# A change to a kernel

A Trainium2 kernel in Tile for eight cores. Each change is traced through the code before it is run; then its result is given, and at the end why.

## The inputs

From the reference program:

~~~python
D_MODEL = 1024
BATCH = 1
SEQ = 256
DEPTH = 2
HEAD_DIM = 64
ROPE_DIM = 16
ROPE_THETA = 500000.0
GRID_W = 64
NA_HEADS = 8
NA_WIN_R = 8
NA_WIN_C = 16
NA_QCOL_BLOCK = 16
NA_KCOL_SPAN = 32
DIFF_HEADS = 4
DIFF_V_DIM = 128
DIFF_Q_BLOCK = 128
DIL_PATTERNS = ((128, 1), (512, 4), (2048, 16))
DIL_HEADS_PER_GROUP = 4
DIL_HEADS = 12
DIL_Q_BLOCK = 64
A_W = 512
B_QK_W = 512
B_V_W = 512
C_W = 768
C_OUT_W = 256
N_BRANCH = 3
IN_W = 3 * A_W + 2 * B_QK_W + B_V_W + 3 * C_W + N_BRANCH * D_MODEL
N_GROUPS = 4
EXPERTS_PER_GROUP = 4
N_EXPERTS = 16
TOP_K = 2
D_FF_EXPERT = D_MODEL // 2
NORM_EPS = 1e-6
SUBLN_EPS = 1e-5
NEG_INF = -1e30
kernel_name = 'hybrid_na_diff_dilated_hmoe_encoder'
_drawn_inputs = setup_float32
def setup_float32(seed: int = 0) -> dict:
    key = jax.random.key(0)
    ks = jax.random.split(key, 22)
    L = DEPTH
    def nrm(k, shape, scale):
        return jax.random.normal(k, shape, jnp.float32) * scale
    return {
        'x': nrm(ks[0], (BATCH, SEQ, D_MODEL), 1.0),
        'w_in': nrm(ks[1], (L, D_MODEL, IN_W), D_MODEL ** -0.5),
        'na_rpb': nrm(ks[2], (L, NA_HEADS, 2 * NA_WIN_R - 1, 2 * NA_WIN_C - 1), 0.02),
        'lam_q1': nrm(ks[3], (L, HEAD_DIM), 0.1),
        'lam_k1': nrm(ks[4], (L, HEAD_DIM), 0.1),
        'lam_q2': nrm(ks[5], (L, HEAD_DIM), 0.1),
        'lam_k2': nrm(ks[6], (L, HEAD_DIM), 0.1),
        'diff_subln': 1.0 + nrm(ks[7], (L, DIFF_V_DIM), 0.01),
        'w_pa': nrm(ks[8], (L, A_W, D_MODEL), A_W ** -0.5),
        'w_pb': nrm(ks[9], (L, B_V_W, D_MODEL), B_V_W ** -0.5),
        'w_pc': nrm(ks[10], (L, C_OUT_W, D_MODEL), C_OUT_W ** -0.5),
        'w_o': nrm(ks[11], (L, D_MODEL, D_MODEL), D_MODEL ** -0.5),
        'norm_mix': 1.0 + nrm(ks[12], (L, D_MODEL), 0.01),
        'norm_ffn': 1.0 + nrm(ks[13], (L, D_MODEL), 0.01),
        'router_group_w': nrm(ks[14], (L, D_MODEL, N_GROUPS), D_MODEL ** -0.5),
        'router_group_b': nrm(ks[15], (L, N_GROUPS), 0.01),
        'router_expert_w': nrm(ks[16], (L, D_MODEL, N_EXPERTS), D_MODEL ** -0.5),
        'router_expert_b': nrm(ks[17], (L, N_EXPERTS), 0.01),
        'w1': nrm(ks[18], (L, N_EXPERTS, D_MODEL, D_FF_EXPERT), D_MODEL ** -0.5),
        'w3': nrm(ks[19], (L, N_EXPERTS, D_MODEL, D_FF_EXPERT), D_MODEL ** -0.5),
        'w2': nrm(ks[20], (L, N_EXPERTS, D_FF_EXPERT, D_MODEL), D_FF_EXPERT ** -0.5),
        'norm_final': 1.0 + nrm(ks[21], (D_MODEL,), 0.01),
    }
def setup_float32(seed=0):
    import zlib
    import numpy as np
    out = dict(_drawn_inputs(seed))
    spreads = {}
    factors = {'na_rpb': 31.501,
     'diff_subln': 15.612,
     'router_group_b': 17.129,
     'router_expert_b': 23.678,
     'norm_final': 29.992,
     'norm_ffn': 4.941}
    for name, (base, spread) in spreads.items():
        noise = np.random.default_rng([zlib.crc32(name.encode()), seed]).standard_normal(out[name].shape)
        drawn = base * np.exp(spread * noise) if base else spread * noise
        out[name] = __import__('jax').numpy.asarray(drawn.astype(out[name].dtype))
    for name, factor in factors.items():
        out[name] = (out[name] * factor).astype(out[name].dtype)
    return out
def setup_inputs():
    return {k: jnp.asarray(v).astype(jnp.bfloat16) for k, v in setup_float32(0).items()}
~~~

## The kernel

This version passes the check below. Parts that the changes do not touch are left out, as marked.

~~~python
import math
import numpy as np
import concourse.bass as bass
from concourse import mybir
F32 = mybir.dt.float32
BF = mybir.dt.bfloat16
F16 = mybir.dt.float16
ACT = mybir.ActivationFunctionType
ALU = mybir.AluOpType
AX = mybir.AxisListType
G8 = [list(range(8))]
ALL = ("core_a", "core_b", "hbm")
NEG = -1e30
# ... lines 14 to 26 left out
def _tables():
# ... lines 28 to 37 left out
    C = np.concatenate([C64, C64], 0)
    S = np.concatenate([S64, S64], 0)
    CS = np.stack([C, S], 1).astype(np.float16)
# ... lines 41 to 44 left out
    R = np.zeros((128, 128), np.float32)
    R[:64, :64] = R64
    R[64:, 64:] = R64
    I = np.eye(128, dtype=np.float32)
    RI = np.stack([R, I], 1).astype(np.float16)
# ... lines 50 to 53 left out
    FI = _bf(np.stack([flip, I], 1))
# ... lines 55 to 58 left out
    maskA = np.tile(m, (2, 8))
    maskA = _bf(maskA)
    mc = np.zeros((2, 128, 3, 256), np.float32)
# ... lines 62 to 67 left out
    mc = _bf(mc.reshape(2 * 128, 768))
    sel = np.zeros((128, 16), np.float32)
    for r in range(8):
        for p in range(16):
            sel[r * 16 + p, p] = 1.0
# ... lines 73 to 82 stand in the diff
    d_ri = nc.inline_tensor(RIn, name="cst_ri")
    d_fi = nc.inline_tensor(FIn, name="cst_fi")
# ... lines 85 to 90 stand in the diff
    pid_pl = pool.partition_id()
    pid_v = dve.partition_id()
    from contextlib import ExitStack
    es = ExitStack()
    with es:
        cp = es.enter_context(tc.sbuf_pool(name="cst", bufs=1))
        wp = es.enter_context(tc.sbuf_pool(name="wts", bufs=1))
        sb = es.enter_context(tc.sbuf_pool(name="sb", bufs=1))
        p2 = es.enter_context(tc.psum_pool(name="ps2", bufs=1))
        pp = es.enter_context(tc.psum_pool(name="ps", bufs=6))
        def psum(shape, dt=F32):
# ... lines 102 to 110 stand in the diff
        act.dma_start(out=fi[:], in_=d_fi[:])
        rot, id16 = ri[:, 0, :], ri[:, 1, :]
        flip, idb = fi[:, 0, :], fi[:, 1, :]
        id32 = cp.tile([128, 128], F32, name="id32")
        ones_b = cp.tile([128, 128], BF, name="ones_b")
        pool.memset(ones_b[:], 1.0)
        ones_f = cp.tile([128, 128], F32, name="ones_f")
        pool.memset(ones_f[:], 1.0)
        rot32 = cp.tile([128, 128], F32, name="rot32")
        pool.tensor_copy(out=rot32[:], in_=rot)
# ... lines 121 to 135 stand in the diff
            wac = wp.tile([128, 8, 3, 256], BF, tag="wac", name="wac")
            wb = wp.tile([128, 8, 3, 128], BF, tag="wb", name="wb")
            v = w_in[l].rearrange("(k p) c -> p k c", p=128)
            for s in (1, 0, 2):
                sp.dma_start(out=wb[:, :, s, :], in_=v[:, :, bass.ds(1536 + s * 512 + (pid_sp // 2) * 128, 128)])
# ... lines 141 to 151 left out
        def load_post(l):
# ... lines 153 to 158 left out
            wo = wp.tile([128, 8, 1024], BF, tag="wo", name="wo")
            for q in range(4):
                sp.dma_start(out=wo[:, 2 * q:2 * q + 2, :], in_=ins["w_o"][l].rearrange("(k p) c -> p k c", p=128)[:, 2 * q:2 * q + 2, :])
            W["p", l] = (wpa, wpb, wpc, wo)
        def load_moe(l):
            r = []
# ... lines 165 to 171 stand in the diff
                    sp.dma_start(out=w3[:, s], in_=ins["w3"][l, e].rearrange("(k p) f -> p k f", p=128)[:, s])
                for h in range(2):
                    s = slice(2 * h, 2 * h + 2)
                    sp.dma_start(out=w2[:, s], in_=ins["w2"][l, e].rearrange("(k p) f -> p k f", p=128)[:, s])
# ... lines 176 to 192 stand in the diff
        for c in range(2):
            for b in range(2):
                pool.tensor_copy(out=tX[:, c, b, :], in_=cs[:, c, :])
                pool.tensor_copy(out=tY[0:64, c, b, :], in_=cs[0:64, c, :])
# ... lines 197 to 199 left out
        biasA, lamt, subg, rw, rb = [], [], [], [], []
        for l in range(2):
            braw = cp.tile([128, 2, 256], BF, name=f"braw{l}")
            for rq in range(4):
# ... lines 204 to 210 stand in the diff
            biasA.append(bm)
# ... lines 212 to 218 stand in the diff
            ls = cp.tile([128, 2], F32, name=f"ls{l}")
            dve.reduce_sum(out=ls[:], in_=lp[:], axis=AX.X)
            le = cp.tile([128, 2], F32, name=f"le{l}")
            act.activation(out=le[:], in_=ls[:], func=ACT.Exp)
            nl = cp.tile([128, 1], F32, name=f"nl{l}")
# ... lines 224 to 254 stand in the diff
        act.activation(out=xln[:], in_=xss[:], func=ACT.Ln, scale=1.0 / 1024, bias=eps[:, 0:1])
# ... lines 256 to 300 stand in the diff
                cc.wait_inc(cc.sems[0], inc, acquire=[dst])
        def gather_xn(xn):
            t = sb.tile([128, 8, 2, 8, 2, 16], F16, tag="xnT", name="xnT")
            bcast(t[:].rearrange("d R h k i p -> d R (h k i p)"), xn[:].rearrange("d h k t -> d (h k t)"), repeat="R d f -> S d R f")
            n = sb.tile([128, 2, 8, 256], F16, name="xnN")
# ... lines 306 to 317 stand in the diff
            sA = psum([128, 2, 256])
            pe.matmul(sA[:].rearrange("p a b -> p (a b)"), lhsT=flip, rhs=biasA[l][:], start=True, stop=False, skip_group_check=True)
            sC = p2.tile([128, 4, 256], F32, name="sC")
            pe.matmul(sC[:, 0:2, :].rearrange("p a b -> p (a b)"), lhsT=idb, rhs=maskC[:, 0:512], start=True, stop=False, skip_group_check=True)
            pe.matmul(sC[:, 2, :], lhsT=idb, rhs=maskC[:, 512:768], start=True, stop=False, skip_group_check=True)
            def proj(out, wsl, moving, prec=2):
                for k in range(8):
                    for h in range(prec):
                        pe.matmul(out, lhsT=wsl(k), rhs=moving(h, k), start=(k == 0 and h == 0), stop=(k == 7 and h == prec - 1), skip_group_check=True)
            allx = lambda h, k: xnN[:, h, k, :]
            halfx = lambda h, k: xq[:, h, k, :]
            def rope(ps, tab, n, dt=F16):
                x16 = sb.tile([128, n], dt, tag=f"rx{n}{dt}", name="x16")
                act.copy(out=x16[:], in_=ps)
                pr = psum([128, n])
# ... lines 333 to 366 left out
            for i in range(2):
                pv = psum([128, 384])
                for k in range(8):
                    for h in range(2):
                        st = xnN[:, h, k, i * 128:(i + 1) * 128]
# ... lines 372 to 387 left out
            def softmax(s, n, w, nm, dt=F16):
                mx = sb.tile([128, n], F32, name=f"mx{nm}")
                if isinstance(s, list):
                    for j in range(n):
                        dve.reduce_max(out=mx[:, j:j + 1], in_=s[j], axis=AX.X)
                else:
                    dve.reduce_max(out=mx[:], in_=s, axis=AX.X)
# ... lines 395 to 401 stand in the diff
                rc = sb.tile([128, n], F32, name=f"rc{nm}")
                dve.reciprocal(out=rc[:], in_=sm[:])
                return P, rc
            def diag(col, nm, dt=F16):
# ... lines 406 to 459 left out
            for j in range(6):
                g, kb = (0, 2, 1)[j // 2], j % 2
# ... lines 462 to 470 left out
            for b in range(3):
                pg = psum([128, 256])
# ... lines 473 to 478 left out
            wpa, wpb, wpc, wo = W["p", l]
            mparts = []
            yBv = yBg[:].rearrange("p (j h) c t -> p j h c t", h=2)
            yCv = yCg[:].rearrange("p (j h) t -> p j (h t)", h=2)
            for b, (wt, yv, n) in enumerate(((wpa, lambda j: yAg[:, j, :], 8), (wpb, lambda j: yBv[:, j // 2, :, j % 2, :], 8), (wpc, lambda j: yCv[:, j, :], 4))):
# ... lines 484 to 495 stand in the diff
            mgv = mg[:].rearrange("c S h i p -> c h i S p")
            act.copy(out=mgv[:, 0], in_=m3v)
# ... lines 498 to 616 stand in the diff
~~~

## The check

Each version is built for the chip and then run in the instruction-level simulator with its race detector on. The run must end, and the outputs must be finite and agree with the reference within bounds. A version can fail by a data race, a semaphore race, a deadlock, NaN or inf, wrong values, a read of memory that it has not written, or a refusal by the build. The simulator fills memory that was never written with NaN and refuses most reads of bytes that still belong to an earlier tile. Tile gives a tile its slot at its first write; tiles of one tag take their slots in the order in which the code first writes them, while other ready work may be reordered; a deadlock over slots is found when the kernel is built.

## Change 1, to the kernel above

~~~diff
--- before.py
+++ after.py
@@ -73,10 +73,15 @@
     selw = np.zeros((128, 2, 32), np.float32)
     selw[:, 0, 0:16] = sel
     selw[:, 1, 16:32] = sel
-    return CS, RI, FI, maskA, mc, selw.astype(np.float16)
+    tri = np.triu(np.ones((128, 128), np.float32), 1)
+    iota = np.tile(np.arange(256, dtype=np.float32), (128, 1))
+    blk = np.zeros((128, 128), np.float32)
+    for a in range(128):
+        blk[a, a % 32::32] = 1.0 / 1024
+    return CS, RI, FI, maskA, mc, selw.astype(np.float16), tri.astype(np.float16), iota, blk
 def kernel(tc, ins, outs):
     nc = tc.nc
-    CSn, RIn, FIn, maskAn, mcn, seln = _tables()
+    CSn, RIn, FIn, maskAn, mcn, seln, trin, iotan, blkn = _tables()
     d_cs = nc.inline_tensor(CSn, name="cst_cs")
     d_csh = nc.inline_tensor(
         np.ascontiguousarray(CSn.reshape(128, 2, 2, 128).transpose(2, 0, 1, 3).reshape(256, 2, 128)), name="cst_csh")
@@ -85,6 +90,9 @@
     d_ma = nc.inline_tensor(maskAn, name="cst_ma")
     d_mc = nc.inline_tensor(mcn, name="cst_mc")
     d_sel = nc.inline_tensor(seln, name="cst_sel")
+    d_tri = nc.inline_tensor(trin, name="cst_tri")
+    d_iota = nc.inline_tensor(iotan, name="cst_iota")
+    d_blk = nc.inline_tensor(blkn, name="cst_blk")
     d_i32 = nc.inline_tensor(np.eye(128, dtype=np.float32), name="cst_i32")
     sp, pool, act, dve, pe = nc.sync, nc.gpsimd, nc.scalar, nc.vector, nc.tensor
     pid_sp = sp.partition_id()
@@ -102,9 +110,10 @@
             return pp.tile(shape, dt, tag="b1", name="b1")
         x_tok = sb.tile([128, 2, 1024], BF, tag="xq", name="x_tok")
         act.dma_start(out=x_tok[:], in_=ins["x"][0].rearrange("(i p) d -> p i d", p=128))
-        x_own = sb.tile([32, 1024], BF, tag="fo", name="x_own")
-        for i in range(2):
-            pool.dma_start(out=x_own[i * 16:(i + 1) * 16, :], in_=ins["x"][0, bass.ds(i * 128 + pid_pl * 16, 16), :])
+        x_own = cp.tile([128, 256], BF, name="x_own")
+        for q in range(4):
+            for i in range(2):
+                pool.dma_start(out=x_own[q * 32 + i * 16:q * 32 + i * 16 + 16, :], in_=ins["x"][0, bass.ds(i * 128 + pid_pl * 16, 16), q * 256:(q + 1) * 256])
         ri = cp.tile([128, 2, 128], F16, name="ri")
         act.dma_start(out=ri[:], in_=d_ri[:])
         fi = cp.tile([128, 2, 128], BF, name="fi")
@@ -121,15 +130,20 @@
         eps = cp.tile([128, 2], F32, name="eps")
         pool.memset(eps[:, 0:1], 1e-6)
         pool.memset(eps[:, 1:2], -0.5)
-        gmix, gffn = [], []
-        for nm, lst in (("norm_mix", gmix), ("norm_ffn", gffn)):
-            for l in range(2):
-                gb = cp.tile([128, 8], BF, name=f"{nm}b{l}")
-                with nc.allow_non_contiguous_dma(reason="small"):
-                    act.dma_start(out=gb[:], in_=ins[nm][l].rearrange("(k p) -> p k", p=128))
-                gf = cp.tile([128, 8], F32, name=f"{nm}f{l}")
-                pool.tensor_copy(out=gf[:], in_=gb[:])
-                lst.append(gf)
+        g0b = cp.tile([128, 8], BF, name="g0b")
+        with nc.allow_non_contiguous_dma(reason="small"):
+            act.dma_start(out=g0b[:], in_=ins["norm_mix"][0].rearrange("(k p) -> p k", p=128))
+        g0 = cp.tile([128, 8], F32, name="g0")
+        pool.tensor_copy(out=g0[:], in_=g0b[:])
+        cs = cp.tile([128, 2, 256], F16, name="cs")
+        act.dma_start(out=cs[:], in_=d_cs[:])
+        act.dma_start(out=id32[:], in_=d_i32[:])
+        maskA = cp.tile([128, 512], BF, name="maskA")
+        act.dma_start(out=maskA[:], in_=d_ma[:])
+        maskC = cp.tile([128, 768], BF, name="maskC")
+        csh = cp.tile([128, 2, 128], F16, name="csh")
+        pool.dma_start(out=maskC[:], in_=d_mc[bass.ds((pid_pl % 2) * 128, 128), :])
+        pool.dma_start(out=csh[:], in_=d_csh[bass.ds((pid_pl % 2) * 128, 128), :, :])
         w_in = ins["w_in"]
         W = {}
         def load_att(l):
@@ -165,7 +179,7 @@
             for e in range(2):
                 w1 = wp.tile([128, 8, 512], BF, tag="w1", bufs=2, name="w1")
                 w3 = wp.tile([128, 8, 512], BF, tag="w3", bufs=2, name="w3")
-                w2 = wp.tile([128, 4, 1024], BF, tag="w2", name="w2")
+                w2 = wp.tile([128, 4, 1024], BF, tag="w2", bufs=2, name="w2")
                 for h in range(2):
                     s = slice(4 * h, 4 * h + 4)
                     sp.dma_start(out=w1[:, s], in_=ins["w1"][l, e].rearrange("(k p) f -> p k f", p=128)[:, s])
@@ -176,17 +190,11 @@
                 r.append((w1, w3, w2))
             W["m", l] = r
         load_att(0)
-        cs = cp.tile([128, 2, 256], F16, name="cs")
-        act.dma_start(out=cs[:], in_=d_cs[:])
-        maskA = cp.tile([128, 512], BF, name="maskA")
-        act.dma_start(out=maskA[:], in_=d_ma[:])
-        maskC = cp.tile([128, 768], BF, name="maskC")
-        csh = cp.tile([128, 2, 128], F16, name="csh")
-        pool.dma_start(out=maskC[:], in_=d_mc[bass.ds((pid_pl % 2) * 128, 128), :])
-        pool.dma_start(out=csh[:], in_=d_csh[bass.ds((pid_pl % 2) * 128, 128), :, :])
         selw = cp.tile([128, 2, 32], F16, name="selw")
-        act.dma_start(out=selw[:], in_=d_sel[:])
-        act.dma_start(out=id32[:], in_=d_i32[:])
+        tri = cp.tile([128, 128], F16, name="tri")
+        iota = cp.tile([128, 256], F32, name="iota")
+        blk = cp.tile([128, 128], F32, name="blk")
+        gmix1, gffn = None, []
         tX = cp.tile([128, 2, 2, 256], F16, name="tX")
         tY = cp.tile([128, 2, 2, 256], F16, name="tY")
         tZ = cp.tile([128, 2, 2, 128], F16, name="tZ")
@@ -204,7 +212,7 @@
                 base = ins["na_rpb"][l, 0]
                 src = bass.AP(base.tensor, l * 465 + (7 - rq) * 31 + 15 - 63, [[1, 64], [31, 4], [1, 64]])
                 with nc.allow_non_contiguous_dma(reason="toeplitz"):
-                    act.dma_start(out=braw[(rq % 2) * 64:(rq % 2) * 64 + 64, rq // 2, :].rearrange("p (a b) -> p a b", a=4), in_=src)
+                    sp.dma_start(out=braw[(rq % 2) * 64:(rq % 2) * 64 + 64, rq // 2, :].rearrange("p (a b) -> p a b", a=4), in_=src)
             bm = cp.tile([128, 512], BF, name=f"biasA{l}")
             dve.scalar_tensor_tensor(out=bm[:], in0=braw[:].rearrange("p a b -> p (a b)"), scalar=8.0, in1=maskA[:],
                                      op0=ALU.mult, op1=ALU.add)
@@ -212,7 +220,7 @@
             lam_init = 0.8 - 0.6 * math.exp(-0.3 * l)
             lv = cp.tile([128, 4, 64], BF, name=f"lv{l}")
             for j, nm in enumerate(("lam_q1", "lam_k1", "lam_q2", "lam_k2")):
-                act.dma_start(out=lv[:, j, :], in_=ins[nm][l:l + 1, :].partition_broadcast(128) if False else ins[nm][l].partition_broadcast(128))
+                sp.dma_start(out=lv[:, j, :], in_=ins[nm][l].partition_broadcast(128))
             lp = cp.tile([128, 2, 64], F32, name=f"lp{l}")
             lvv = lv[:].rearrange("p (a b) d -> p a b d", b=2)
             dve.tensor_tensor(out=lp[:], in0=lvv[:, :, 0, :], in1=lvv[:, :, 1, :], op=ALU.mult)
@@ -224,31 +232,43 @@
             dve.scalar_tensor_tensor(out=nl[:], in0=le[:, 1:2], scalar=-lam_init, in1=le[:, 0:1], op0=ALU.add, op1=ALU.subtract)
             lamt.append(nl)
             sgb = cp.tile([128, 128], BF, name=f"sgb{l}")
-            act.dma_start(out=sgb[:], in_=ins["diff_subln"][l].partition_broadcast(128))
+            sp.dma_start(out=sgb[:], in_=ins["diff_subln"][l].partition_broadcast(128))
             sg = cp.tile([128, 128], F32, name=f"sg{l}")
             pool.tensor_scalar(out=sg[:], in0=sgb[:], scalar1=(1.0 - lam_init), scalar2=None, op0=ALU.mult)
             subg.append(sg)
             r = cp.tile([128, 8, 20], BF, name=f"rw{l}")
             with nc.allow_non_contiguous_dma(reason="small"):
-                act.dma_start(out=r[:, :, 0:4], in_=ins["router_group_w"][l].rearrange("(k p) c -> p k c", p=128))
-                act.dma_start(out=r[:, :, 4:20], in_=ins["router_expert_w"][l].rearrange("(k p) c -> p k c", p=128))
+                sp.dma_start(out=r[:, :, 0:4], in_=ins["router_group_w"][l].rearrange("(k p) c -> p k c", p=128))
+                sp.dma_start(out=r[:, :, 4:20], in_=ins["router_expert_w"][l].rearrange("(k p) c -> p k c", p=128))
             rw.append(r)
-            bb = cp.tile([128, 20], BF, name=f"rbb{l}")
-            act.dma_start(out=bb[:, 0:4], in_=ins["router_group_b"][l].partition_broadcast(128))
-            act.dma_start(out=bb[:, 4:20], in_=ins["router_expert_b"][l].partition_broadcast(128))
-            bf = cp.tile([128, 20], F32, name=f"rbf{l}")
+            bb = cp.tile([32, 20], BF, name=f"rbb{l}")
+            sp.dma_start(out=bb[:, 0:4], in_=ins["router_group_b"][l].partition_broadcast(32))
+            sp.dma_start(out=bb[:, 4:20], in_=ins["router_expert_b"][l].partition_broadcast(32))
+            bf = cp.tile([32, 20], F32, name=f"rbf{l}")
             pool.tensor_copy(out=bf[:], in_=bb[:])
             rb.append(bf)
-        gfin_b = cp.tile([32, 1024], BF, name="gfin_b")
-        act.dma_start(out=gfin_b[:], in_=ins["norm_final"][:].partition_broadcast(32))
+        sp.dma_start(out=blk[:], in_=d_blk[:])
+        sp.dma_start(out=tri[:], in_=d_tri[:])
+        sp.dma_start(out=iota[:], in_=d_iota[:])
+        sp.dma_start(out=selw[:], in_=d_sel[:])
+        def load_g(src, nm):
+            t = cp.tile([128, 256], BF, name=nm)
+            for q in range(4):
+                sp.dma_start(out=t[q * 32:(q + 1) * 32, :], in_=src[q * 256:(q + 1) * 256].partition_broadcast(32))
+            return t
+        gffn = [load_g(ins["norm_ffn"][0], "gffn0")]
         load_gate(0)
         load_post(0)
         load_moe(0)
-        hT = cp.tile([128, 8, 32], F32, name="hT")
+        gmix1 = load_g(ins["norm_mix"][1], "gmix1")
+        gffn.append(load_g(ins["norm_ffn"][1], "gffn1"))
+        gfin = load_g(ins["norm_final"], "gfin")
+        hres = cp.tile([128, 256], F32, name="hres")
+        pool.tensor_copy(out=hres[:], in_=x_own[:])
         xnN = sb.tile([128, 8, 256], F16, name="xnN")
         act.preload_act_table_set("natural_log_exp_and_others")
         xss = sb.tile([128, 2], F32, name="xss")
-        xsq = sb.tile([128, 1024], F16, tag="etmp", name="xsq")
+        xsq = sb.tile([128, 1024], F16, tag="yo", name="xsq")
         for i in range(2):
             act.activation(out=xsq[:], in_=x_tok[:, i, :], func=ACT.Square, accum_out=xss[:, i:i + 1])
         xln = sb.tile([128, 2], F32, name="xln")
@@ -256,45 +276,45 @@
         xrs = sb.tile([128, 2], F32, name="xrs")
         act.activation(out=xrs[:], in_=xln[:], func=ACT.Exp, scale=-0.5)
         act.preload_act_table_set("exp_and_others")
-        xrd = sb.tile([128, 2, 128], F32, name="xrd")
+        xrd = sb.tile([128, 2, 128], F32, tag="th", name="xrd")
         for i in range(2):
             dve.tensor_scalar(out=xrd[:, i, :], in0=id32[:], scalar1=xrs[:, i:i + 1], scalar2=None, op0=ALU.mult)
         pb = psum([128, 256])
         pe.matmul(pb[:], lhsT=ones_f[:], rhs=xrd[:].rearrange("p i t -> p (i t)"), start=True, stop=True)
-        rsb = sb.tile([128, 256], F32, name="rsb")
+        rsb = sb.tile([128, 256], F32, tag="u", name="rsb")
         act.copy(out=rsb[:], in_=pb[:])
         xnN = sb.tile([128, 2, 8, 256], F16, name="xnN")
         for k in range(8):
             pt = psum([128, 2, 128], BF)
             for i in range(2):
                 pe.transpose(pt[:, i, :], x_tok[:, i, k * 128:(k + 1) * 128], idb)
-            x32 = sb.tile([128, 256], F32, tag="x32", bufs=2, name="x32")
-            dve.scalar_tensor_tensor(out=x32[:], in0=pt[:].rearrange("d i t -> d (i t)"), scalar=gmix[0][:, k:k + 1], in1=rsb[:], op0=ALU.mult, op1=ALU.mult)
+            x32 = sb.tile([128, 256], F32, tag=f"z{k % 2}", name="x32")
+            dve.scalar_tensor_tensor(out=x32[:], in0=pt[:].rearrange("d i t -> d (i t)"), scalar=g0[:, k:k + 1], in1=rsb[:], op0=ALU.mult, op1=ALU.mult)
             act.copy(out=xnN[:, 0, k, :], in_=x32[:])
             pool.tensor_tensor(out=xnN[:, 1, k, :], in0=x32[:], in1=xnN[:, 0, k, :], op=ALU.subtract)
-        for k in range(8):
-            pt = psum([128, 32], BF)
-            pe.transpose(pt[:], x_own[:, k * 128:(k + 1) * 128], idb[0:32, 0:32])
-            dve.tensor_copy(out=hT[:, k, :], in_=pt[:])
-        def norm_T(g):
-            act.preload_act_table_set("natural_log_exp_and_others")
-            sq = sb.tile([128, 8, 32], BF, tag="nsq", name="nsq")
-            act.activation(out=sq[:], in_=hT[:], func=ACT.Square)
-            ps = psum([128, 32])
-            for k in range(8):
-                pe.matmul(ps[:], lhsT=ones_b[:], rhs=sq[:, k, :], start=(k == 0), stop=(k == 7))
-            hg = sb.tile([128, 8, 32], F32, tag="nhg", name="nhg")
-            dve.tensor_tensor(out=hg[:], in0=hT[:], in1=g[:].unsqueeze(2).broadcast_to([128, 8, 32]), op=ALU.mult)
-            ln = sb.tile([128, 32], F32, tag="nln", name="nln")
-            act.activation(out=ln[:], in_=ps[:], func=ACT.Ln, scale=1.0 / 1024, bias=eps[:, 0:1])
-            rs = sb.tile([128, 32], F32, tag="nrs", name="nrs")
-            act.activation(out=rs[:], in_=ln[:], func=ACT.Exp, scale=-0.5)
-            act.preload_act_table_set("exp_and_others")
-            dve.tensor_tensor(out=hg[:], in0=hg[:], in1=rs[:].unsqueeze(1).broadcast_to([128, 8, 32]), op=ALU.mult)
-            xn = sb.tile([128, 2, 8, 32], F16, tag="nxn", name="nxn")
-            act.copy(out=xn[:, 0], in_=hg[:])
-            dve.tensor_tensor(out=xn[:, 1], in0=hg[:], in1=xn[:, 0], op=ALU.subtract)
+        def norm(g):
+            sq = sb.tile([128, 256], F16, tag="nsq", name="nsq")
+            ss = sb.tile([128, 1], F32, tag="nss", name="nss")
+            act.activation(out=sq[:], in_=hres[:], func=ACT.Square, scale=1.0 / 32, accum_out=ss[:])
+            ps = psum([128, 1])
+            pe.matmul(ps[:], lhsT=blk[:], rhs=ss[:], start=True, stop=True)
+            ms = sb.tile([128, 1], F32, tag="nms", name="nms")
+            dve.tensor_scalar(out=ms[:], in0=ps[:], scalar1=1024.0, scalar2=1e-6, op0=ALU.mult, op1=ALU.add)
+            rs = sb.tile([128, 1], F32, tag="nrs", name="nrs")
+            pool.tensor_tensor(out=rs[:], in0=ms[:], in1=eps[:, 1:2], op=ALU.pow)
+            xn = sb.tile([128, 256], F32, tag="nxn", name="nxn")
+            dve.scalar_tensor_tensor(out=xn[:], in0=hres[:], scalar=rs[:], in1=g[:], op0=ALU.mult, op1=ALU.mult)
             return xn
+        def transposed(xn):
+            pt = psum([128, 2, 128])
+            for c in range(2):
+                pe.transpose(pt[:, c, :], xn[:, c * 128:(c + 1) * 128], id32[:])
+            xt = sb.tile([128, 2, 8, 32], F16, tag="nxt", name="nxt")
+            src = pt[:].rearrange("d c (q t) -> d c q t", q=4)
+            xtv = xt[:].rearrange("d h (q c) t -> d h c q t", c=2)
+            act.copy(out=xtv[:, 0], in_=src)
+            dve.tensor_tensor(out=xtv[:, 1], in0=src, in1=xtv[:, 0], op=ALU.subtract)
+            return xt
         def bcast(dst, src, **kw):
             with tc.collective(replica_groups=G8, shared_outs=[dst], sems=1) as cc:
                 inc = cc.remote_dma_broadcast_einops(dst, src, remote_sem=cc.sems[0], **kw)
@@ -306,12 +326,10 @@
             for h in range(2):
                 for i in range(2):
                     (dve if h == 0 else pool).tensor_copy(out=n[:, h, :, i * 128:(i + 1) * 128].rearrange("d k (R p) -> d R k p", R=8), in_=t[:, :, h, :, i, :])
-            return t, n
-        def nat(t, k):
-            return t[:, :, k, :, :].rearrange("d R i p -> d i R p")
+            return n
         for l in range(2):
             if l == 1:
-                xnT, xnN = gather_xn(norm_T(gmix[1]))
+                xnN = gather_xn(transposed(norm(gmix1)))
             wac, wb, wg = W["ac", l], W["b", l], W["g", l]
             xq = sb.tile([128, 2, 8, 128], F16, tag="xq", name="xq")
             pool.tensor_copy(out=xq[:].rearrange("d h k t -> d (h k) t"), in_=xnN[:].rearrange("d h k t -> d (h k) t")[:, :, bass.ds((pid_pl % 2) * 128, 128)])
@@ -395,7 +413,7 @@
                     s = [s[:, j, :] for j in range(n)]
                 nb = sb.tile([128, n], F32, name=f"nb{nm}")
                 dve.tensor_scalar(out=nb[:], in0=mx[:], scalar1=-0.125, scalar2=None, op0=ALU.mult)
-                P = sb.tile([128, n, w], dt, name=f"P{nm}")
+                P = sb.tile([128, n, w], dt, tag="Y" if nm == "B" else f"P{nm}", bufs=2 if nm == "B" else 1, name=f"P{nm}")
                 sm = sb.tile([128, n], F32, name=f"sm{nm}")
                 for j in range(n):
                     act.activation(out=P[:, j, :], in_=s[j], func=ACT.Exp, scale=0.125, bias=nb[:, j:j + 1], accum_out=sm[:, j:j + 1])
@@ -484,12 +502,12 @@
                 po = psum([128, 256])
                 for j in range(n):
                     pe.matmul(po[:], lhsT=wt[:, j // 2 if b == 1 else j, :], rhs=yv(j), start=(j == 0), stop=(j == n - 1))
-                m = sb.tile([128, 256], F32, name=f"m{b}")
+                m = sb.tile([128, 256], F32, tag=("z0", "z1", "zlo")[b], name=f"m{b}")
                 dve.scalar_tensor_tensor(out=m[:], in0=tg[:, b, :], scalar=1.0, in1=po[:], op0=ALU.add, op1=ALU.mult)
                 mparts.append(m)
-            m01 = sb.tile([128, 256], F32, name="m01")
+            m01 = mparts[0]
             pool.tensor_tensor(out=m01[:], in0=mparts[0][:], in1=mparts[1][:], op=ALU.add)
-            m3 = sb.tile([128, 256], F32, name="m3")
+            m3 = mparts[2]
             dve.tensor_tensor(out=m3[:], in0=m01[:], in1=mparts[2][:], op=ALU.add)
             m3v = m3[:].rearrange("c (i S p) -> c i S p", i=2, S=8)
             mg = sb.tile([128, 8, 2, 2, 16], F16, name="mg")
@@ -498,119 +516,195 @@
             dve.tensor_tensor(out=mgv[:, 1], in0=m3v, in1=mgv[:, 0], op=ALU.subtract)
             mga = sb.tile([128, 8, 64], F16, name="mga")
             bcast(mga[:], mg[:].rearrange("c S h i p -> c S (h i p)"), rearrange="R c S t -> S c R t")
-            pw = psum([128, 8, 64])
-            for c in range(8):
-                for k in range(8):
-                    pe.matmul(pw[:, c, :], lhsT=wo[:, k, c * 128:(c + 1) * 128], rhs=mga[:, k, :], start=(k == 0), stop=(k == 7), skip_group_check=True)
-            for h in range(2):
-                dve.scalar_tensor_tensor(out=hT[:], in0=pw[:, :, h * 32:(h + 1) * 32], scalar=0.5, in1=hT[:], op0=ALU.mult, op1=ALU.add)
-            xnT, xnN = gather_xn(norm_T(gffn[l]))
-            pl = psum([128, 2, 20])
+            pw = psum([128, 256])
+            for k in range(8):
+                for hl in range(2):
+                    for q in range(4):
+                        pe.matmul(pw[q * 32:(q + 1) * 32, :], lhsT=mga[:, k, hl * 32:(hl + 1) * 32], rhs=wo[:, k, q * 256:(q + 1) * 256],
+                                  start=(k == 0 and hl == 0), stop=(k == 7 and hl == 1), tile_position=(0, q * 32), skip_group_check=True)
+            dve.scalar_tensor_tensor(out=hres[:], in0=pw[:], scalar=0.5, in1=hres[:], op0=ALU.mult, op1=ALU.add)
+            np_ = 2 if l == 0 else 1
+            xn = norm(gffn[l])
+            xnt = sb.tile([128, np_, 256], F16, name=f"xnt{l}")
+            xt = transposed(xn)
+            act.copy(out=xnt[:, 0, :], in_=xn[:])
+            if np_ == 2:
+                dve.tensor_tensor(out=xnt[:, 1, :], in0=xn[:], in1=xnt[:, 0, :], op=ALU.subtract)
+            xgt = sb.tile([128, 2, 4, np_, 256], F16, tag="xnT", name="xgt")
+            with tc.collective(replica_groups=G8, shared_outs=[xgt[:]], sems=1) as cc:
+                inc = 0
+                for q in range(4):
+                    inc += cc.remote_dma_broadcast_einops(xgt[:, :, q].rearrange("t i c f -> t i (c f)"), xnt[q * 32:(q + 1) * 32].rearrange("t c f -> t (c f)"),
+                                                          remote_sem=cc.sems[0], repeat="R (i p) f -> S (R p) i f", sizes={"i": 2})
+                cc.wait_inc(cc.sems[0], inc, acquire=[xgt[:]])
+            pl = psum([32, 20])
+            for kh in range(16):
+                k, hl = kh // 2, kh % 2
+                pe.matmul(pl[:], lhsT=xt[:, hl, k, :], rhs=rw[l][:, k, :], start=(kh == 0), stop=(kh == 15))
+            lg = sb.tile([32, 20], F32, name="lg")
+            dve.tensor_tensor(out=lg[:], in0=pl[:], in1=rb[l][:], op=ALU.add)
+            st = sb.tile([32, 8], F32, name="rst")
+            dve.reduce_max(out=st[:, 0:1], in_=lg[:, 0:4], axis=AX.X)
+            gd = sb.tile([32, 4], F32, name="gd")
+            dve.tensor_scalar(out=gd[:], in0=lg[:, 0:4], scalar1=st[:, 0:1], scalar2=None, op0=ALU.subtract)
+            ge = sb.tile([32, 4], F32, name="ge")
+            act.activation(out=ge[:], in_=gd[:], func=ACT.Exp, accum_out=st[:, 5:6])
+            gk = sb.tile([32, 4], F32, name="gk")
+            dve.tensor_scalar(out=gk[:], in0=gd[:], scalar1=0.0, scalar2=NEG, op0=ALU.is_lt, op1=ALU.mult)
+            el = sb.tile([32, 4, 4], F32, name="el")
+            dve.tensor_tensor(out=el[:], in0=lg[:, 4:20].rearrange("p (g e) -> p g e", g=4), in1=gk[:].unsqueeze(2).broadcast_to([32, 4, 4]), op=ALU.add)
+            elf = el[:].rearrange("p g e -> p (g e)")
+            dve.reduce_max(out=st[:, 1:2], in_=elf, axis=AX.X)
+            k1 = sb.tile([32, 16], F32, name="k1")
+            dve.tensor_scalar(out=k1[:], in0=elf, scalar1=st[:, 1:2], scalar2=None, op0=ALU.is_equal)
+            e2 = sb.tile([32, 16], F32, name="e2")
+            dve.scalar_tensor_tensor(out=e2[:], in0=k1[:], scalar=NEG, in1=elf, op0=ALU.mult, op1=ALU.add)
+            dve.reduce_max(out=st[:, 2:3], in_=e2[:], axis=AX.X)
+            dve.tensor_tensor(out=st[:, 3:4], in0=st[:, 2:3], in1=st[:, 1:2], op=ALU.subtract)
+            act.activation(out=st[:, 4:5], in_=st[:, 3:4], func=ACT.Exp)
+            c2 = sb.tile([32, 16], F32, name="c2")
+            dve.tensor_scalar(out=c2[:], in0=e2[:], scalar1=st[:, 2:3], scalar2=st[:, 4:5], op0=ALU.is_equal, op1=ALU.mult)
+            dve.tensor_tensor(out=c2[:], in0=c2[:], in1=k1[:], op=ALU.add)
+            dve.scalar_tensor_tensor(out=st[:, 6:7], in0=st[:, 4:5], scalar=1.0, in1=st[:, 5:6], op0=ALU.add, op1=ALU.mult)
+            dve.tensor_scalar(out=st[:, 6:7], in0=st[:, 6:7], scalar1=2.0, scalar2=None, op0=ALU.mult)
+            dve.reciprocal(out=st[:, 7:8], in_=st[:, 6:7])
+            cw = sb.tile([32, 16], F32, name="cw")
+            dve.tensor_scalar(out=cw[:], in0=c2[:], scalar1=st[:, 7:8], scalar2=None, op0=ALU.mult)
+            cwg = sb.tile([128, 2, 16], F32, name="cwg")
+            bcast(cwg[:], cw[:], repeat="R (i p) e -> S (R p) i e", sizes={"i": 2})
+            co = sb.tile([128, 2, 2], F32, name="co")
+            dve.tensor_copy(out=co[:], in_=cwg[:, :, bass.ds(pid_v * 2, 2)])
+            mk = sb.tile([128, 2, 2], F16, name="mk")
+            dve.tensor_scalar(out=mk[:], in0=co[:], scalar1=0.0, scalar2=None, op0=ALU.is_gt)
+            mkf = sb.tile([128, 2, 2], F32, name="mkf")
+            pool.tensor_copy(out=mkf[:], in_=mk[:])
+            chl = sb.tile([128, 2, 2, 2], F16, name="chl")
+            pool.tensor_copy(out=chl[:, :, 0, :], in_=co[:])
+            pool.tensor_tensor(out=chl[:, :, 1, :], in0=co[:], in1=chl[:, :, 0, :], op=ALU.subtract)
+            ppos = psum([128, 3, 2])
+            pe.matmul(ppos[:, 0, :], lhsT=tri[:], rhs=mk[:, 0, :], start=True, stop=True, skip_group_check=True)
+            pe.matmul(ppos[:, 1, :], lhsT=tri[:], rhs=mk[:, 1, :], start=False, stop=False, skip_group_check=True)
+            pe.matmul(ppos[:, 1, :], lhsT=ones_b[:], rhs=mk[:, 0, :], start=False, stop=True, skip_group_check=True)
             for i in range(2):
-                for kh in range(16):
-                    k, h = kh // 2, kh % 2
-                    pe.matmul(pl[:, i, :], lhsT=xnN[:, h, k, i * 128:(i + 1) * 128], rhs=rw[l][:, k, :], start=(kh == 0), stop=(kh == 15), skip_group_check=True)
-            lg = sb.tile([128, 2, 20], F32, name="lg")
-            dve.tensor_tensor(out=lg[:], in0=pl[:], in1=rb[l][:].unsqueeze(1).broadcast_to([128, 2, 20]), op=ALU.add)
-            st = sb.tile([128, 2, 8], F32, name="rst")
-            dve.reduce_max(out=st[:, :, 0], in_=lg[:, :, 0:4], axis=AX.X)
-            gd = sb.tile([128, 2, 4], F32, name="gd")
-            dve.tensor_tensor(out=gd[:], in0=lg[:, :, 0:4], in1=st[:, :, 0:1].broadcast_to([128, 2, 4]), op=ALU.subtract)
-            ge = sb.tile([128, 2, 4], F32, name="ge")
-            act.activation(out=ge[:], in_=gd[:], func=ACT.Exp)
-            gk = sb.tile([128, 2, 4], F32, name="gk")
-            dve.tensor_scalar(out=gk[:], in0=gd[:], scalar1=0.0, scalar2=NEG, op0=ALU.is_lt, op1=ALU.mult)
-            el = sb.tile([128, 2, 4, 4], F32, name="el")
-            dve.tensor_tensor(out=el[:], in0=lg[:, :, 4:20].rearrange("p i (g e) -> p i g e", g=4),
-                              in1=gk[:].unsqueeze(3).broadcast_to([128, 2, 4, 4]), op=ALU.add)
-            elf = el[:].rearrange("p i g e -> p i (g e)")
-            dve.reduce_max(out=st[:, :, 1], in_=elf, axis=AX.X)
-            k1 = sb.tile([128, 2, 16], F32, name="k1")
-            dve.tensor_tensor(out=k1[:], in0=elf, in1=st[:, :, 1:2].broadcast_to([128, 2, 16]), op=ALU.is_equal)
-            e2 = sb.tile([128, 2, 16], F32, name="e2")
-            dve.scalar_tensor_tensor(out=e2[:], in0=k1[:], scalar=NEG, in1=elf, op0=ALU.mult, op1=ALU.add)
-            dve.reduce_max(out=st[:, :, 2], in_=e2[:], axis=AX.X)
-            k2 = sb.tile([128, 2, 16], F32, name="k2")
-            dve.tensor_tensor(out=k2[:], in0=e2[:], in1=st[:, :, 2:3].broadcast_to([128, 2, 16]), op=ALU.is_equal)
-            dve.tensor_tensor(out=st[:, :, 3], in0=st[:, :, 2], in1=st[:, :, 1], op=ALU.subtract)
-            act.activation(out=st[:, :, 4], in_=st[:, :, 3], func=ACT.Exp)
-            dve.reduce_sum(out=st[:, :, 5], in_=ge[:], axis=AX.X)
-            dve.scalar_tensor_tensor(out=st[:, :, 6], in0=st[:, :, 4], scalar=1.0, in1=st[:, :, 5], op0=ALU.add, op1=ALU.mult)
-            dve.tensor_scalar(out=st[:, :, 6], in0=st[:, :, 6], scalar1=2.0, scalar2=None, op0=ALU.mult)
-            dve.reciprocal(out=st[:, :, 7], in_=st[:, :, 6])
-            cw = sb.tile([128, 2, 16], F32, name="cw")
-            dve.tensor_tensor(out=cw[:], in0=k2[:], in1=st[:, :, 4:5].broadcast_to([128, 2, 16]), op=ALU.mult)
-            dve.tensor_tensor(out=cw[:], in0=cw[:], in1=k1[:], op=ALU.add)
-            dve.tensor_tensor(out=cw[:], in0=cw[:], in1=st[:, :, 7:8].broadcast_to([128, 2, 16]), op=ALU.mult)
-            co = sb.tile([128, 2, 2], F32, name="co")
-            dve.tensor_copy(out=co[:], in_=cw[:, :, bass.ds(pid_v * 2, 2)])
-            tmp = sb.tile([128, 2, 1024], F32, tag="etmp", name="etmp")
-            yo = sb.tile([128, 2, 2, 1024], F16, name="yo")
-            np_ = 2 if l == 0 else 1
-            for e in range(2):
-                w1, w3, w2 = W["m", l][e]
-                a16 = sb.tile([128, 2, 4, 256], F16, tag="a16", name="a16")
-                for f in range(4):
-                    p1 = psum([128, 256])
-                    p3 = psum([128, 256])
-                    proj(p1[:], lambda k: w1[:, k, f * 128:(f + 1) * 128], allx, np_)
-                    proj(p3[:], lambda k: w3[:, k, f * 128:(f + 1) * 128], allx, np_)
-                    th = sb.tile([128, 256], F32, tag="th", bufs=2, name="th")
-                    act.activation(out=th[:], in_=p1[:], func=ACT.Tanh, scale=0.5)
-                    u = sb.tile([128, 256], F32, tag="u", bufs=2, name="u")
-                    dve.scalar_tensor_tensor(out=u[:], in0=th[:], scalar=1.0, in1=p1[:], op0=ALU.add, op1=ALU.mult)
-                    dve.tensor_tensor(out=u[:], in0=u[:], in1=p3[:], op=ALU.mult)
-                    act.copy(out=a16[:, 0, f, :], in_=u[:])
-                    if l == 0:
-                        dve.tensor_tensor(out=a16[:, 1, f, :], in0=u[:], in1=a16[:, 0, f, :], op=ALU.subtract)
+                pe.matmul(ppos[:, 2, :], lhsT=ones_b[:], rhs=mk[:, i, :], start=False, stop=(i == 1), skip_group_check=True)
+            pos = sb.tile([128, 3, 2], F32, name="pos")
+            dve.tensor_copy(out=pos[:], in_=ppos[:])
+            cnt = sb.tile([1, 1], mybir.dt.int32, name="cnt")
+            dve.tensor_reduce(out=cnt[:], in_=pos[0:1, 2, :], axis=AX.X, op=ALU.max)
+            yo = sb.tile([128, 2, 2, np_, 512], F16, tag="yo", name="yo")
+            def experts(base):
+                sel = sb.tile([128, 2, 2, 64], F16, tag="sel", name="sel")
                 for i in range(2):
-                    for hh in range(2):
-                        po = psum([128, 512])
+                    for e in range(2):
+                        dve.tensor_scalar(out=sel[:, i, e, :], in0=iota[:, base:base + 64], scalar1=pos[:, i, e:e + 1], scalar2=mkf[:, i, e:e + 1], op0=ALU.is_equal, op1=ALU.mult)
+                selm = sel[:].rearrange("t i e s -> t i (e s)")
+                xg = sb.tile([128, 8, np_, 2, 64], F16, tag="xg", name="xg")
+                step = 4 // np_
+                for kb in range(0, 8, step):
+                    pg = psum([128, step, np_, 128])
+                    for k in range(kb, kb + step):
+                        for hl in range(np_):
+                            for i in range(2):
+                                pe.matmul(pg[:, k - kb, hl, :], lhsT=xgt[:, i, k // 2, hl, (k % 2) * 128:(k % 2) * 128 + 128], rhs=selm[:, i, :], start=(i == 0), stop=(i == 1), skip_group_check=True)
+                    dst = xg[:, kb:kb + step].rearrange("d k h e s -> d k h (e s)")
+                    if (kb // step) % 2:
+                        act.copy(out=dst, in_=pg[:])
+                    else:
+                        dve.tensor_copy(out=dst, in_=pg[:])
+                pst = psum([128, 2, 128], F16)
+                for i in range(2):
+                    pe.transpose(pst[:, i, :], selm[:, i, :], id16)
+                selT = sb.tile([128, 2, 128], F16, tag="selT", name="selT")
+                act.copy(out=selT[:], in_=pst[:])
+                pws = psum([128, 2, 2])
+                for i in range(2):
+                    pe.matmul(pws[:].rearrange("s h e -> s (h e)"), lhsT=selm[:, i, :], rhs=chl[:, i].rearrange("t h e -> t (h e)"), start=(i == 0), stop=(i == 1))
+                wsl = sb.tile([128, 1], F32, tag="wsl", name="wsl")
+                for e in range(2):
+                    r = slice(e * 64, e * 64 + 64)
+                    dve.reduce_sum(out=wsl[r, :], in_=pws[r, :, e], axis=AX.X)
+                am = []
+                for e in range(2):
+                    w1, w3, w2 = W["m", l][e]
+                    p13 = [psum([128, 4, np_, 64]) for _ in range(2)]
+                    for j, w in enumerate((w1, w3)):
                         for f in range(4):
-                            for h in range(np_):
-                                pe.matmul(po[:], lhsT=a16[:, h, f, i * 128:(i + 1) * 128], rhs=w2[:, f, hh * 512:(hh + 1) * 512], start=(f == 0 and h == 0), stop=(f == 3 and h == np_ - 1))
-                        s = slice(hh * 512, hh * 512 + 512)
-                        if e == 0:
-                            act.activation(out=tmp[:, i, s], in_=po[:], func=ACT.Copy, scale=co[:, i, 0:1])
+                            for k in range(8):
+                                pe.matmul(p13[j][:, f], lhsT=w[:, k, f * 128:(f + 1) * 128], rhs=xg[:, k, :, e, :], start=(k == 0), stop=(k == 7), skip_group_check=True)
+                    th = sb.tile([128, 4, 64], F32, tag="th", name="th")
+                    u = sb.tile([128, 4, 64], F32, tag="u", name="u")
+                    a = sb.tile([128, np_, 4, 64], F16, tag="a16", bufs=2, name="a16")
+                    if np_ == 2:
+                        z = []
+                        for j in range(2):
+                            lo = sb.tile([128, 4, 64], F32, tag="zlo", name="zlo")
+                            act.copy(out=lo[:], in_=p13[j][:, :, 1, :])
+                            zz = sb.tile([128, 4, 64], F32, tag=f"z{j}", name="z")
+                            dve.tensor_tensor(out=zz[:], in0=p13[j][:, :, 0, :], in1=lo[:], op=ALU.add)
+                            z.append(zz[:])
+                    else:
+                        z = [p13[j][:, :, 0, :] for j in range(2)]
+                    act.activation(out=th[:], in_=z[0], func=ACT.Tanh, scale=0.5)
+                    dve.scalar_tensor_tensor(out=u[:], in0=th[:], scalar=1.0, in1=z[0], op0=ALU.add, op1=ALU.mult)
+                    if np_ == 2:
+                        dve.tensor_tensor(out=u[:], in0=u[:], in1=z[1], op=ALU.mult)
+                        act.copy(out=a[:, 0], in_=u[:])
+                        dve.tensor_tensor(out=a[:, 1], in0=u[:], in1=a[:, 0], op=ALU.subtract)
+                    else:
+                        dve.tensor_tensor(out=a[:, 0], in0=u[:], in1=z[1], op=ALU.mult)
+                    am.append(a)
+                for hh in range(2):
+                    py = psum([128, 512])
+                    for f in range(4):
+                        for hl in range(np_):
+                            for e in range(2):
+                                pe.matmul(py[e * 64:(e + 1) * 64, :], lhsT=am[e][:, hl, f, :], rhs=W["m", l][e][2][:, f, hh * 512:(hh + 1) * 512],
+                                          start=(f == 0 and hl == 0), stop=(f == 3 and hl == np_ - 1), tile_position=(0, e * 64), skip_group_check=True)
+                    Y = sb.tile([128, np_, 512], F16, tag="Y", bufs=2, name="Y")
+                    act.activation(out=Y[:, 0], in_=py[:], func=ACT.Copy, scale=wsl[:])
+                    if np_ == 2:
+                        dve.scalar_tensor_tensor(out=Y[:, 1], in0=py[:], scalar=wsl[:], in1=Y[:, 0], op0=ALU.mult, op1=ALU.subtract)
+                    for i in range(2):
+                        ps = psum([128, 512])
+                        for hl in range(np_):
+                            pe.matmul(ps[:], lhsT=selT[:, i, :], rhs=Y[:, hl, :], start=(hl == 0), stop=(hl == np_ - 1))
+                        o = yo[:, hh, i]
+                        if base == 0:
+                            act.copy(out=o[:, 0], in_=ps[:])
+                            if np_ == 2:
+                                dve.tensor_tensor(out=o[:, 1], in0=ps[:], in1=o[:, 0], op=ALU.subtract)
                         else:
-                            dve.scalar_tensor_tensor(out=tmp[:, i, s], in0=po[:], scalar=co[:, i, 1:2], in1=tmp[:, i, s], op0=ALU.mult, op1=ALU.add)
-                            act.copy(out=yo[:, 0, i, s], in_=tmp[:, i, s])
-                            if l == 0:
-                                pool.tensor_tensor(out=yo[:, 1, i, s], in0=tmp[:, i, s], in1=yo[:, 0, i, s], op=ALU.subtract)
+                            y32 = sb.tile([128, 512], F32, tag="y32", name="y32")
+                            dve.tensor_tensor(out=y32[:], in0=ps[:], in1=o[:, 0], op=ALU.add)
+                            if np_ == 2:
+                                dve.tensor_tensor(out=y32[:], in0=y32[:], in1=o[:, 1], op=ALU.add)
+                            dve.tensor_copy(out=o[:, 0], in_=y32[:])
+                            if np_ == 2:
+                                dve.tensor_tensor(out=o[:, 1], in0=y32[:], in1=o[:, 0], op=ALU.subtract)
+            experts(0)
+            ET = mybir.EngineType
+            rv = nc.values_load(cnt[0:1, 0:1], engines=[ET.PE, ET.DVE, ET.Activation, ET.Pool], min_val=0, max_val=256)
+            with tc.If(rv > 64):
+                for base in (64, 128, 192):
+                    experts(base)
             if l == 0:
                 load_moe(1)
-            yr = sb.tile([128, 2, 2, 1024], F16, tag="xnT", name="yr")
-            for h in range(np_):
-                bcast(yr[:, h], yo[:, h], rearrange="R (S p) i d -> S (R p) i d")
-            if l == 0:
-                pr = psum([128, 8, 2, 16])
-                for k in range(8):
-                    for i in range(2):
-                        for h in range(2):
-                            pe.matmul(pr[:, k, i, :], lhsT=yr[:, h, i, k * 128:(k + 1) * 128], rhs=selw[:, 0, 0:16], start=(h == 0), stop=(h == 1), skip_group_check=True)
-                dve.tensor_tensor(out=hT[:], in0=pr[:].rearrange("d k i p -> d k (i p)"), in1=hT[:], op=ALU.add)
-        pf = [psum([32, 512]) for _ in range(2)]
-        for k in range(8):
-            pe.matmul(pf[k // 4][:, (k % 4) * 128:(k % 4) * 128 + 128], lhsT=hT[:, k, :], rhs=id32[:], start=(k % 4 == 0), stop=False, skip_group_check=True)
-        for hh in range(2):
+            yr = sb.tile([128, 2, 2, np_, 512], F16, tag="xnT", name="yr")
+            for hh in range(2):
+                bcast(yr[:, hh].rearrange("t i c f -> t (i c f)"), yo[:, hh].rearrange("t i c f -> t (i c f)"), rearrange="R (S p) f -> S (R p) f")
+            pr = psum([128, 256])
             for i in range(2):
-                pe.matmul(pf[hh][:], lhsT=selw[:, i, :], rhs=yr[:, 0, i, hh * 512:(hh + 1) * 512], start=False, stop=(i == 1), skip_group_check=True)
-        act.preload_act_table_set("natural_log_exp_and_others")
-        fss = sb.tile([32, 2], F32, name="fss")
-        fsq = sb.tile([32, 512], F16, name="fsq")
-        for hh in range(2):
-            act.activation(out=fsq[:], in_=pf[hh][:], func=ACT.Square, accum_out=fss[:, hh:hh + 1])
-        fs = sb.tile([32, 1], F32, name="fs")
-        dve.tensor_tensor(out=fs[:], in0=fss[:, 0:1], in1=fss[:, 1:2], op=ALU.add)
-        fln = sb.tile([32, 1], F32, name="fln")
-        act.activation(out=fln[:], in_=fs[:], func=ACT.Ln, scale=1.0 / 1024, bias=eps[0:32, 0:1])
-        frs = sb.tile([32, 1], F32, name="frs")
-        act.activation(out=frs[:], in_=fln[:], func=ACT.Exp, scale=-0.5)
-        fo = sb.tile([32, 1024], BF, tag="fo", name="fo")
-        for hh in range(2):
-            s = slice(hh * 512, hh * 512 + 512)
-            dve.scalar_tensor_tensor(out=fo[:, s], in0=pf[hh][:], scalar=frs[:], in1=gfin_b[:, s], op0=ALU.mult, op1=ALU.mult)
-        fog = wp.tile([32, 8, 1024], BF, tag="wo", name="fog")
+                for hl in range(np_):
+                    for q in range(4):
+                        pe.matmul(pr[q * 32:(q + 1) * 32, :], lhsT=selw[:, i, :], rhs=yr[:, q // 2, i, hl, (q % 2) * 256:(q % 2) * 256 + 256],
+                                  start=(i == 0 and hl == 0), stop=(i == 1 and hl == np_ - 1), tile_position=(0, q * 32), skip_group_check=True)
+            dve.tensor_tensor(out=hres[:], in0=pr[:], in1=hres[:], op=ALU.add)
+        xn = norm(gfin)
+        fo = sb.tile([128, 256], BF, tag="fo", name="fo")
+        act.copy(out=fo[:], in_=xn[:])
+        fog = sb.tile([128, 8, 256], BF, tag="yo", name="fog")
         bcast(fog[:], fo[:], repeat="R t d -> S t R d")
         for i in range(2):
-            sp.dma_start(out=outs[0][0, i * 128:(i + 1) * 128, :].rearrange("(R p) d -> p R d", R=8), in_=fog[i * 16:(i + 1) * 16, :, :])
+            for q in range(4):
+                (sp, act)[q % 2].dma_start(out=outs[0][0, i * 128:(i + 1) * 128, q * 256:(q + 1) * 256].rearrange("(R p) d -> p R d", R=8),
+                                           in_=fog[q * 32 + i * 16:q * 32 + i * 16 + 16, :, :])
~~~

### Trace

1. Hunks in order.
   - `_tables` and inline tensors: adds `tri`, `iota`, `blk`.
   - `x_own`: becomes [128,256] in `cp`, row `q*32+i*16+p`.
   - Gains: `g0` replaces `gmix`/`gffn`; mask and `cs` DMAs move earlier.
   - `w2`: `bufs=2`. Small loads move from `act` to `sp`. `rb` is [32,20].
   - `load_g`, `hres`; start-up tiles take tags `yo`, `th`, `u`, `z0`, `z1`.
   - `norm`/`transposed` replace `norm_T`; `gather_xn` returns only `n`.
   - `PB` moves to tag `Y`; `m0..m2` to `z0`, `z1`, `zlo`.
   - `wo` product, router, slot-compacted `experts`, `tc.If`, combine and output are rewritten.

2. New names and moved reads. `id32` is made above its new DMA; `maskA`, `maskC`, `cs`, `csh` are created and loaded before `tX` or `bm` read them. `gmix1` starts as `None` and is set by `load_g(ins["norm_mix"][1], "gmix1")` before the layer loop. `load_g` fills partitions 0-31, 32-63, 64-95, 96-127, so all four quarters are written. `nat`, `hT` and `gfin_b` vanish; every printed use is gone too. The left-out lines cannot be checked.

3. Residual layout. For q=0, i=0 `x_own` rows 0-15 get tokens pid*16 onward, columns 0-255; for q=3, i=1 rows 112-127 get tokens 128+pid*16, columns 768-1023. `pw` quarter q takes `lhsT=mga[:, k, hl*32:...]` (columns (i p)) and `wo` columns q*256. The rows and columns agree.

4. Does one quarter's start clear another's sums in `pw`? The order is q=0..3 within each (k,hl), and start is true only at k=0, hl=0. The Trainium skill's PSUM page limits the clear to the bank times the quadrants written. M=32 at `tile_position=(0, q*32)` touches one quadrant, so each quarter clears only itself. `pr` has the same form, and `py` uses 64 rows, two quadrants per e. Column tiles may share a bank in disjoint partitions; no two row tiles are involved.

5. `norm`. `scale=1.0/32` under Square makes `ss` = sum(h²)/1024 over 256 columns. `blk[a, a % 32::32]` joins rows a, a±32 and so on with weight 1/1024; `scalar1=1024.0` removes that, giving the mean over 1024 features plus 1e-6. The power reads `eps[:, 1:2]`, set to -0.5 by the memset. `pool.tensor_tensor` reads SBUF only, since `ms` was evacuated by `dve`.

6. `transposed`. Feature q*256+c*128+d lands in `xt` block 2q+c through `(q c)`. `pt` is F32, as the input is, 1024 B, one bank. DVE's subtract has one PSUM input and one SBUF input. Its [128,2,8,32] shape suits `gather_xn`.

7. `xgt` exchange. Four broadcasts share one semaphore. Could the wait pass early? `inc +=` sums all four, and the wait takes the full sum, so no partial count suffices. Source row q*32+i*16+p goes to partition R*16+p, index i, which is token i*128+R*16+p. The q slices of `xgt` are disjoint and all four are written.

8. Tag `xnT`, one slot: `xgt`, `yr`, then in layer 1 `t`, `xgt`, `yr`. Each is at most 8192 B (2*4*2*256*2; 2*2*2*512*2). `xgt`'s last readers are the `pg` matmuls, also those inside the If, and `yr` is first written afterwards. A peer's remote write into this slot is governed by `shared_outs=[dst]` in the collective; its ready signals are what peers wait for.

9. Router. `pl` [32,20] is one 16-product group. `st` columns: 0,1,2,3 by DVE, 5 by `accum_out`, 4 by Exp, then 6, 7; each read follows its write. The masked group values are -1e30, and the chosen group has four experts, so the second maximum is a real one. The factor 2 in `st[:, 6:7]` matches the missing half in `th+1`.

10. `ppos`. The first product starts, clearing the whole bank. The second, `start=False` on columns 2-3, finds clear bits and overwrites; `ones_b` times `mk[:, 0]` then adds. Columns 4-5: i=0 overwrites, i=1 adds. `tri` is strictly upper, so lhsT.T counts earlier tokens. Nothing unwritten is read.

11. `experts(0)`. `pg` at np_=2: 2*2*128*4 = 2048 B; at np_=1: 4*1*128*4 = 2048 B. `p13` is 4*2*64*4 = 2048 B. Each start clears bits only, and earlier f or k groups are complete, so their data stays. `pws` rows 0-63 read e=0, rows 64-127 read e=1, so `wsl` is fully written before `scale=wsl[:]`.

12. Two PSUM inputs on DVE? At np_=2 `lo` is copied to SBUF first, then `zz` adds one PSUM operand. At np_=1 `u` multiplies `z[1]` alone. `Y[:, 1]` reads `py` and SBUF `Y[:, 0]`. All have one PSUM tensor.

13. PSUM slots: `sC` takes 2 banks, `b1` 6. At most the two `p13` tiles are held while e=1 asks for two more; the first pair frees without needing the later one. Tags `z0`, `z1`, `zlo`, `th`, `u` free in order; `a16` and `w2` need two at once and have `bufs=2`. `Y` has two, and `PB` is dead by then. No cycle.

14. The If. Trips 64, 128, 192 end at `iota` column 256, in bounds. Unused slots are zero and give zero. `o[:, 0]` was written at base 0. Its body uses PE, DVE and ACT, all in the `values_load` list, and holds no collective, so cores may branch differently. Does SP's absence matter? `load_moe(1)` is SP work but stands outside the block; Tile makes its slot waits. The Trainium skill does not say how the builder treats an unlisted engine.

15. Space: `w2` adds 8192 B, `xg` 4096, `Y` about 2-4 KiB, `y32` 2048, `iota` 1024. Against that, `etmp` gives back 8192, `m*` about 5 KiB, `x32`, `xrd`, `rsb` 4 KiB, `gfin_b` and the old `fo` about 3.5 KiB. Net growth is small.

16. Output. `fog[q*32+i*16+p, R]` goes to row i*128+R*16+p, column q*256, agreeing with step 3. `fog` (4096 B) takes the `yo` slot after layer 1's broadcast.

17. Weighing: no fault followed. The riskiest new access is the data-dependent If rewriting `yo`; `if base == 0:` closes its first write, and `experts(0)` stands before the If. Precision keeps the hi/lo split in layer 0 and for routing. The forecast is a pass, with the builder's handling of the runtime branch the main uncertainty.

Verdict before the run: it passes the check (chance of passing: 77 in 100).

### Result

The version passed the check.

## Why change 1 passed

A near version deadlocked:

~~~text
concourse.bass_interp.DeadlockException: Deadlock detected!
Tile w2_290 (needed by I-295, InstDMACopy from kernel.py::189) is waiting for a slot of tag 'w2' (without tag= or offset=, a tile's tag is its name) of pool 'wts' (bufs=1); all of that tag's slots are held by w2_281.
Tile w1_2129 (needed by I-2132, InstDMACopy from kernel.py::185) is waiting for a slot of tag 'w1' (without tag= or offset=, a tile's tag is its name) of pool 'wts' (bufs=2); all of that tag's slots are held by w1_279, w1_288.
[cut]
~~~

From that version to this one:

~~~diff
--- before.py
+++ after.py
@@ -180,5 +180,5 @@
                 w1 = wp.tile([128, 8, 512], BF, tag="w1", bufs=2, name="w1")
                 w3 = wp.tile([128, 8, 512], BF, tag="w3", bufs=2, name="w3")
-                w2 = wp.tile([128, 4, 1024], BF, tag="w2", name="w2")
+                w2 = wp.tile([128, 4, 1024], BF, tag="w2", bufs=2, name="w2")
                 for h in range(2):
                     s = slice(4 * h, 4 * h + 4)
@@ -414,5 +414,5 @@
                 nb = sb.tile([128, n], F32, name=f"nb{nm}")
                 dve.tensor_scalar(out=nb[:], in0=mx[:], scalar1=-0.125, scalar2=None, op0=ALU.mult)
-                P = sb.tile([128, n, w], dt, name=f"P{nm}")
+                P = sb.tile([128, n, w], dt, tag="Y" if nm == "B" else f"P{nm}", bufs=2 if nm == "B" else 1, name=f"P{nm}")
                 sm = sb.tile([128, n], F32, name=f"sm{nm}")
                 for j in range(n):
@@ -503,5 +503,5 @@
                 for j in range(n):
                     pe.matmul(po[:], lhsT=wt[:, j // 2 if b == 1 else j, :], rhs=yv(j), start=(j == 0), stop=(j == n - 1))
-                m = sb.tile([128, 256], F32, name=f"m{b}")
+                m = sb.tile([128, 256], F32, tag=("z0", "z1", "zlo")[b], name=f"m{b}")
                 dve.scalar_tensor_tensor(out=m[:], in0=tg[:, b, :], scalar=1.0, in1=po[:], op0=ALU.add, op1=ALU.mult)
                 mparts.append(m)
@@ -599,5 +599,5 @@
                         dve.tensor_scalar(out=sel[:, i, e, :], in0=iota[:, base:base + 64], scalar1=pos[:, i, e:e + 1], scalar2=mkf[:, i, e:e + 1], op0=ALU.is_equal, op1=ALU.mult)
                 selm = sel[:].rearrange("t i e s -> t i (e s)")
-                xg = sb.tile([128, 8, np_, 2, 64], F16, tag=f"xg{np_}", name="xg")
+                xg = sb.tile([128, 8, np_, 2, 64], F16, tag="xg", name="xg")
                 step = 4 // np_
                 for kb in range(0, 8, step):
~~~

The place that could most easily have broken is the slot count of `w2`. `load_moe(l)` makes two `w2` tiles, one per expert. The old expert loop finished with expert 0's `w2` before it read expert 1's, so one slot sufficed. The new `experts` reads both in one `py` group: `for e in range(2)` is innermost, over `W["m", l][e][2][:, f, ...]`. Expert 0's tile is therefore still needed after expert 1's tile is first needed, and the calls inside `tc.If` read both again. The line that keeps this right is `w2 = wp.tile([128, 4, 1024], BF, tag="w2", bufs=2, name="w2")`.

The near version lacked that `bufs=2`. Its message says w2_290 waits for the one slot of tag 'w2', held by w2_281: likely expert 1's tile behind expert 0's. w2_281 cannot be released before its last `py` product, which comes after products that need w2_290. The second line, w1_2129 behind w1_279 and w1_288, likely follows: `load_moe(1)` wants slots whose readers include the later `experts` calls, stuck behind the first. The rule, that a slot frees only after all accessors of its tile, comes from Tile's release rule; the message names the tag and the holders.

On a chip. No chip run of this version is shown, and a pass in the simulator leaves that open.

The trace in hindsight. The forecast was right. Step 13 decided it: "`a16` and `w2` need two at once and have `bufs=2`". It gave the fact without running the `py` loop that makes it so.

Step 1 is false where it says "`g0` replaces `gmix`/`gffn`": `g0` replaces `gmix[0]` only; `gmix1` and a new `gffn` come from `load_g`.

Step 15's "Net growth is small" is a guess: it leaves out, among others, `hres`, the four `load_g` tiles and `z0`, `z1`, `zlo`, and the size of `PB` is not printed. The pass settles that the pools fit. It also settles step 14's doubt about the builder and the branch, for this kernel. Step 13's "`PB` is dead by then" rested partly on left-out lines.

To carry over. When a loop that used one weight tile per expert in turn is changed to interleave both experts, or to read them again later, check that the tag has a slot for every tile alive at once.
